# A change to a kernel

A Trainium2 kernel in Tile for eight cores. Each change is traced through the code before it is run; then its result is given, and at the end why.

## The inputs

From the reference program:

~~~python
D_MODEL = 2048
BATCH = 1
SEQ = 256
DEPTH = 1
CHUNK = 64
N_LEFT_CHUNKS = 8
BAND = (N_LEFT_CHUNKS + 1) * CHUNK
ATT_WIDTH = D_MODEL // 2
ATT_HEADS = 8
ATT_HEAD_DIM = ATT_WIDTH // ATT_HEADS
MAX_REL = 128
REL_SIZE = 2 * MAX_REL + 1
GRN_WIDTH = D_MODEL - ATT_WIDTH
GRN_HEADS = 8
GRN_KEY_DIM = GRN_WIDTH // GRN_HEADS
GRN_VAL_DIM = GRN_WIDTH // GRN_HEADS
MIX_WIDTH = ATT_WIDTH + GRN_WIDTH
IN_COLS = 3 * ATT_WIDTH + 4 * GRN_WIDTH
D_FF = -(-8 * D_MODEL // (3 * 256)) * 256
EPS = 1e-6
kernel_name = "hybrid_chunk_attn_hgrn2_block"
_drawn_inputs = setup_float32
def setup_float32(seed: int = 0) -> dict:
    key = jax.random.key(0)
    ks = jax.random.split(key, 16)
    f32 = jnp.float32
    x = jax.random.normal(ks[0], (BATCH, SEQ, D_MODEL), f32)
    norm1_gain = 1.0 + 0.02 * jax.random.normal(ks[1], (DEPTH, D_MODEL), f32)
    w_in = jax.random.normal(ks[2], (DEPTH, D_MODEL, IN_COLS), f32) * D_MODEL ** -0.5
    rel_bias = 0.1 * jax.random.normal(ks[3], (DEPTH, ATT_HEADS, REL_SIZE), f32)
    lower_bounds = 0.1 * jax.random.normal(ks[4], (DEPTH + 1, GRN_WIDTH), f32)
    grn_norm_gain = 1.0 + 0.02 * jax.random.normal(ks[5], (DEPTH, GRN_VAL_DIM), f32)
    attn_out_gain = 1.0 + 0.02 * jax.random.normal(ks[6], (DEPTH, ATT_WIDTH), f32)
    w_out = jax.random.normal(ks[7], (DEPTH, MIX_WIDTH, D_MODEL), f32) * MIX_WIDTH ** -0.5
    norm2_gain = 1.0 + 0.02 * jax.random.normal(ks[8], (DEPTH, D_MODEL), f32)
    w_gate = jax.random.normal(ks[9], (DEPTH, D_MODEL, D_FF), f32) * D_MODEL ** -0.5
    w_up = jax.random.normal(ks[10], (DEPTH, D_MODEL, D_FF), f32) * D_MODEL ** -0.5
    w_down = jax.random.normal(ks[11], (DEPTH, D_FF, D_MODEL), f32) * D_FF ** -0.5
    final_gain = 1.0 + 0.02 * jax.random.normal(ks[12], (D_MODEL,), f32)
    return {"x": x, "norm1_gain": norm1_gain, "w_in": w_in, "rel_bias": rel_bias,
            "lower_bounds": lower_bounds, "grn_norm_gain": grn_norm_gain,
            "attn_out_gain": attn_out_gain, "w_out": w_out, "norm2_gain": norm2_gain,
            "w_gate": w_gate, "w_up": w_up, "w_down": w_down, "final_gain": final_gain}
def setup_float32(seed=0):
    import zlib
    import numpy as np
    out = dict(_drawn_inputs(seed))
    spreads = {}
    factors = {'lower_bounds': 8.0,
     'grn_norm_gain': 6.814,
     'attn_out_gain': 4.566,
     'norm2_gain': 4.718,
     'final_gain': 2.903}
    for name, (base, spread) in spreads.items():
        noise = np.random.default_rng([zlib.crc32(name.encode()), seed]).standard_normal(out[name].shape)
        drawn = base * np.exp(spread * noise) if base else spread * noise
        out[name] = __import__('jax').numpy.asarray(drawn.astype(out[name].dtype))
    for name, factor in factors.items():
        out[name] = (out[name] * factor).astype(out[name].dtype)
    return out
def setup_inputs():
    return {k: jnp.asarray(v).astype(jnp.bfloat16) for k, v in setup_float32(0).items()}
~~~

## The kernel

This version passes the check below.

~~~python
import concourse.bass as bass
from concourse import mybir
BF = mybir.dt.bfloat16
F32 = mybir.dt.float32
U8 = mybir.dt.uint8
ACT = mybir.ActivationFunctionType
ALU = mybir.AluOpType
AXX = mybir.AxisListType.X
EPS = 1e-6
G8 = [list(range(8))]
A8 = ("core_a", "core_b", "hbm")
SCALE = 128 ** -0.5
SYNC = mybir.DependencyInfo(mybir.DependencyClass.Sync, mybir.DependencyReason.DATA)
def input_shard_spec():
    return {
        "rel_bias": (None, A8, None),
        "lower_bounds": (None, A8),
        "attn_out_gain": (None, A8),
        "w_out": (None, None, A8),
        "norm2_gain": (None, A8),
        "w_gate": (None, None, A8),
        "w_up": (None, None, A8),
        "w_down": (None, None, A8),
        "final_gain": (A8,),
    }
def kernel(tc, ins, outs):
    nc = tc.nc
    with tc.sbuf_pool(name="sb", bufs=1) as sb:
        with tc.manual_schedule():
            _body(tc, nc, ins, outs, sb)
def _body(tc, nc, ins, outs, sb):
    early = tc.psum_pool(name="ps", bufs=8)
    pp = early.__enter__()
    def bank(dt=F32):
        return pp.tile([128, 512 if dt == F32 else 1024], dt, name="bank", tag="bank")
    def T(name, shape, dt=BF, tag=None):
        return sb.tile(shape, dt, name=name, **({"tag": tag} if tag else {}))
    V, A, P, PE, SP = nc.vector, nc.scalar, nc.gpsimd, nc.tensor, nc.sync
    wm = T("wm", [128, 512])
    V.memset(wm[:].bitcast(F32), 0.0)
    def warm(n):
        wb = bank()
        for _ in range(n):
            PE.matmul(wb[:], lhsT=wm[:, 0:128], rhs=wm[:], start=True, stop=True)
    warm(5)
    inflight = []
    def load(out, in_, depth=4, after=(), eng=SP):
        i_ = eng.dma_start(out=out, in_=in_).ins
        deps = [d for d in after]
        if depth and len(inflight) >= depth:
            deps.append(inflight[-depth])
        for d in deps:
            tc.add_manual_dep(i_, d.name, SYNC, reason="load pacing")
        inflight.append(i_)
        return i_
    x = ins["x"][0]
    xs = T("xs", [128, 2, 2048])
    xsf = xs[:].rearrange("p h c -> p (h c)")
    xv = x.rearrange("(h p) c -> p h c", p=128)
    for c in range(4):
        load(xs[:, :, c * 512:(c + 1) * 512], xv[:, :, c * 512:(c + 1) * 512], depth=0)
    pid = SP.partition_id()
    par = pid % 2
    pr = pid // 2
    wv = ins["w_in"][0].rearrange("(k p) c -> p k c", p=128)
    winb = T("winb", [128, 3, 16, 256])
    win = [winb[:, r] for r in range(3)]
    wg_own = T("wgown", [128, 16, 128])
    tbase = [4096 - par * 1024, par * 1024, 5120 - par * 3072]
    qoff = [((pr + 3 - r) % 4) * 256 for r in range(3)]
    col = [SP.snap(tbase[r] + qoff[r]) for r in range(3)]
    gcol = SP.snap(pid * 128 + 6144)
    owncol = SP.snap(pid * 256)
    def load_win(r, k0, k1, **kw):
        load(win[r][:, k0:k1, :], wv[:, k0:k1, bass.ds(col[r], 256)], **kw)
    A.preload_act_table_set("natural_log_exp_and_others")
    g1r = T("g1r", [16, 128])
    A.dma_start(out=g1r[:], in_=ins["norm1_gain"][0].rearrange("(k p) -> k p", p=128))
    apid = A.partition_id()
    acol = A.snap((4096 - (apid % 2) * 1024) + ((apid // 2 + 3) % 4) * 256)
    for c in range(4):
        load(win[0][:, 4 * c:4 * c + 4, :], wv[:, 4 * c:4 * c + 4, bass.ds(acol, 256)], depth=0, eng=A)
    identf = T("identf", [128, 128], F32)
    P.memset(identf[:], 0.0)
    P.affine_select(out=identf[:], in_=identf[:], compare_op=ALU.not_equal, fill=1.0, base=0,
                    pattern=[[-1, 128]], channel_multiplier=1)
    ident = T("ident", [128, 128])
    V.tensor_copy(ident[:], identf[:])
    rext = nc.dram_tensor("rext", [512], BF)
    rb = ins["rel_bias"][0]
    P.dma_start(out=rext[0:257].rearrange("(o c) -> o c", o=1), in_=rb[0:1, 0:257])
    P.dma_start(out=rext[257:512].rearrange("(c o) -> c o", o=1), in_=rb[0:1, 256:257].broadcast_to([255, 1]))
    lbr = T("lbr", [128, 2])
    P.dma_start(out=lbr[:], in_=ins["lower_bounds"].rearrange("r p -> p r"))
    gn = T("gn", [128, 1])
    P.dma_start(out=gn[:], in_=ins["grn_norm_gain"].rearrange("o p -> p o"))
    ag = T("ag", [128, 1])
    P.dma_start(out=ag[:], in_=ins["attn_out_gain"].rearrange("o p -> p o"))
    g2 = T("g2", [128, 2])
    P.dma_start(out=g2[:], in_=ins["norm2_gain"][0].rearrange("(b p) -> p b", p=128))
    fg = T("fg", [128, 256])
    P.dma_start(out=fg[:], in_=ins["final_gain"][:].rearrange("(o c) -> o c", o=1).broadcast_to([128, 256]))
    anti = T("anti", [128, 128])
    P.memset(anti[:], 0.0)
    P.affine_select(out=anti[:], in_=anti[:], compare_op=ALU.not_equal, fill=1.0, base=-127,
                    pattern=[[1, 128]], channel_multiplier=1)
    cmf = T("cmf", [128, 128], F32)
    P.memset(cmf[:], 1.0)
    P.affine_select(out=cmf[:], in_=cmf[:], compare_op=ALU.is_ge, fill=0.0, base=0,
                    pattern=[[1, 128]], channel_multiplier=-1)
    ones = T("ones", [128, 128])
    V.memset(ones[:], 1.0)
    ones8 = T("ones8", [8, 128], F32)
    V.memset(ones8[:], 1.0)
    epsb = T("epsb", [128, 1], F32)
    V.memset(epsb[:], EPS)
    g1p = bank(BF)
    PE.transpose(g1p[:, 0:16], g1r[:], ident[0:16, 0:16])
    g1 = T("g1", [128, 16], F32)
    V.tensor_copy(g1[:], g1p[:, 0:16])
    sndb = T("sndb", [128, 3, 8, 256])
    rcvb = T("rcvb", [128, 3072], F32)
    snd = [sndb[:, 0], sndb[:, 0], sndb[:, 1]]
    rcv2 = [rcvb[:, 1024 * r:1024 * r + 1024].bitcast(BF).rearrange("p (s t) -> p s t", s=8) for r in range(2)]
    rcv = [rcv2[0], rcv2[0], rcv2[1]]
    for r in (0, 2):
        P.memset(snd[r].rearrange("p s t -> p (s t)").bitcast(F32), 0.0)
    hk = T("hk", [128, 2, 128])
    for b in range(2):
        src = rext[1 + 128 * b:1 + 128 * b + 128]
        P.dma_start(out=hk[:, b, :], in_=bass.AP(tensor=src.tensor, offset=src.offset, ap=[[1, 128], [1, 128]]))
    def rsqrt_mean(out, in_, n, tmp):
        p = out.shape[0]
        A.activation(tmp, in_, ACT.Ln, bias=epsb[0:p, :], scale=1.0 / n)
        A.activation(out, tmp, ACT.Exp, scale=-0.5)
    vpid = V.partition_id()
    vpr = vpid // 2
    vq = [V.snap(((vpr + 3 - r) % 4) * 2) for r in range(3)]
    ppid = P.partition_id()
    pp1 = P.snap(((ppid // 2 + 2) % 4) * 2)
    vp = [V.snap(((vpr + r + 1) % 4) * 2) for r in range(3)]
    xt = T("xt", [128, 16, 256])
    xo = T("xo", [128, 2, 2, 128], F32)
    junk = xo[:, 0].rearrange("p b t -> p (b t)").bitcast(BF)
    loc = [None] + [T(f"loc{r}", [128, 2, 256]) for r in (1, 2)]
    mx = [T(f"mx{h}", [128, 2, 128]) for h in range(2)]
    mall = [T(f"mall{h}", [128, 8, 2, 128]) for h in range(2)]
    sa = [T(f"sa{h}", [1, 128], F32) for h in range(2)]
    saall = [T(f"saall{h}", [8, 128], F32) for h in range(2)]
    x2g = [T(f"x2g{h}", [128, 2, 128]) for h in range(2)]
    h2b = T("h2b", [128, 2, 8, 2, 128])
    h2 = [h2b[:, h] for h in range(2)]
    sx = [T(f"sx{h}", [1, 128], F32) for h in range(2)]
    sxall = [T(f"sxall{h}", [8, 128], F32) for h in range(2)]
    sndf = sndb[:].rearrange("p r s t -> p (r s t)")
    ff = [sndf[:, 768 * h:768 * h + 768].rearrange("p (n t) -> p n t", n=6) for h in range(2)]
    gsb, slb, usb = [sndf[:, 1536 * i:1536 * i + 1536].bitcast(F32).rearrange("p (n t) -> p n t", n=6)
                     for i in (1, 2, 3)]
    fall = [T(f"fall{h}", [128, 8, 5, 128]) for h in range(2)]
    fall5 = [mall[0][0:64, 4 * h:4 * h + 4].rearrange("p r s t -> p (r s t)").rearrange("p (r t) -> p r t", r=8)
             for h in range(2)]
    fin = [T(f"fin{h}", [128, 129], F32) for h in range(2)]
    finall = [rcvb[:, 1032 * h:1032 * h + 1032].rearrange("p (r c) -> p r c", r=8) for h in range(2)]
    wo = T("wo", [128, 16, 256])
    wov = ins["w_out"][0].rearrange("(k p) c -> p k c", p=128)
    wgu = T("wgu", [128, 16, 2, 704])
    gv = ins["w_gate"][0].rearrange("(k p) c -> p k c", p=128)
    uv = ins["w_up"][0].rearrange("(k p) c -> p k c", p=128)
    wl = xsf[:, 0:2048].rearrange("p (k c) -> p k c", k=16)
    wd = winb[:].rearrange("p r k c -> p (r k c)").rearrange("p (r b c) -> p r b c", r=8, b=6)
    dv = ins["w_down"][0].rearrange("(r q) c -> r q c", q=704)
    def load_gu(c0, c1, **kw):
        for c in range(c0, c1):
            load(wgu[:, 2 * c:2 * c + 2, 0, :], gv[:, 2 * c:2 * c + 2, :], **kw)
            load(wgu[:, 2 * c:2 * c + 2, 1, :], uv[:, 2 * c:2 * c + 2, :])
    shared = [t[:] for t in [rcvb] + mall + saall + [h2b] + sxall + fall]
    with tc.collective(replica_groups=G8, shared_outs=shared, sems=17) as cc:
        sems = list(cc.sems)
        def send(dst, src, pattern="R p f -> S p R f", a2a=False):
            s = sems.pop(0)
            kw = {"rearrange": pattern} if a2a else {"repeat": pattern}
            inc = cc.remote_dma_broadcast_einops(dst, src, remote_sem=s, **kw)
            return (s, inc, dst)
        def recv(tok):
            cc.wait_inc(tok[0], tok[1], acquire=[tok[2]])
        ss1 = T("ss1", [128, 2, 4], F32)
        pj = [None] * 3
        def proj(r, k0, k1):
            if k0 == 0:
                pj[r] = bank()
            for k in range(k0, k1):
                for b in range(2):
                    PE.matmul(pj[r][:, b * 256:(b + 1) * 256], lhsT=win[r][:, k, b * 128:(b + 1) * 128],
                              rhs=xt[:, k, :], start=(k == 0 and b == 0), stop=(k == 15), skip_group_check=True)
        for c in range(4):
            pt = bank(BF)
            ptv = pt[:].rearrange("p (k h t) -> p k h t", k=4, h=2)
            for k in range(4):
                for h in range(2):
                    cc_ = (4 * c + k) * 128
                    PE.transpose(ptv[:, k, h, :], xs[:, h, cc_:cc_ + 128], ident[:])
            V.tensor_tensor(xt[:, 4 * c:4 * c + 3, :], pt[:, 0:768].rearrange("p (k t) -> p k t", k=3),
                            g1[:, 4 * c:4 * c + 3].unsqueeze(2).broadcast_to([128, 3, 256]), op=ALU.mult)
            A.activation(xt[:, 4 * c + 3, :], pt[:, 768:1024], ACT.Copy, scale=g1[:, 4 * c + 3:4 * c + 4])
            for h in range(2):
                A.activation(junk, xs[:, h, c * 512:(c + 1) * 512], ACT.Square, accum_out=ss1[:, h, c:c + 1])
        proj(0, 0, 16)
        def evac(r):
            src = pj[r][:].rearrange("p (b t) -> p b t", b=2)
            return V.tensor_copy(snd[r][:, bass.ds(vq[r], 2), :], src)
        for r in (1, 2):
            for c in range(4):
                load_win(r, 4 * c, 4 * c + 4)
        evac(0)
        s1 = T("s1", [128, 2], F32)
        V.tensor_reduce(s1[:], ss1[:], axis=AXX, op=ALU.add)
        rs1 = T("rs1", [128, 2], F32)
        s1t = T("s1t", [128, 2], F32)
        rsqrt_mean(rs1[:], s1[:], 2048, s1t[:])
        mq = T("mq", [1, 128])
        V.memset(mq[:], 0.0)
        V.memset(mq[:, 0:64], 1.0)
        mk = T("mk", [1, 128])
        V.memset(mk[:], 0.0)
        V.memset(mk[:, 64:128], -1e30)
        cm = T("cm", [128, 256], U8)
        for h in range(2):
            V.tensor_copy(cm[:, 128 * h:128 * h + 128], cmf[:])
            V.memset(cm[0:64, 128 * h + 64:128 * h + 128], 0)
        cmask = T("cmask", [128, 256], F32)
        V.memset(cmask[:], 1.0)
        for c in range(4):
            V.memset(cmask[:, 64 * c:64 * c + 1], 0.0)
        at = T("at", [128, 2, 128])
        V.memset(at[:], 0.0)
        lbe = T("lbe", [128, 4], F32)
        V.tensor_tensor(lbe[:, 0:1], lbr[:, 1:2], lbr[:, 0:1], op=ALU.subtract)
        A.activation(lbe[:, 0:1], lbe[:, 0:1], ACT.Exp)
        V.tensor_scalar(lbe[:, 0:1], lbe[:, 0:1], 1.0, None, op0=ALU.add)
        V.reciprocal(lbe[:, 1:2], lbe[:, 0:1])
        V.tensor_scalar(lbe[:, 2:3], lbe[:, 1:2], -1.0, 1.0, op0=ALU.mult, op1=ALU.add)
        gnf = T("gnf", [128, 1], F32)
        V.tensor_copy(gnf[:], gn[:])
        agf = T("agf", [128, 1], F32)
        V.tensor_copy(agf[:], ag[:])
        g2f = T("g2f", [128, 2], F32)
        V.tensor_copy(g2f[:], g2[:])
        proj(1, 0, 8)
        proj(1, 8, 16)
        rbp = bank()
        for h in range(2):
            PE.matmul(rbp[:, h * 128:(h + 1) * 128], lhsT=rs1[:, h:h + 1].broadcast_to([128, 128]),
                      rhs=identf[:], start=True, stop=True)
        rbc = T("rbc", [128, 256], F32)
        A.copy(rbc[:], rbp[:, 0:256])
        rbq = T("rbq", [128, 256], F32)
        P.tensor_scalar(rbq[:], rbc[:], SCALE, None, op0=ALU.mult)
        e1 = evac(1)
        a0 = send(rcv[0], snd[0], "R p S f -> S p R f", a2a=True)
        load_wg = lambda c, **kw: load(wg_own[:, 4 * c:4 * c + 4, :], wv[:, 4 * c:4 * c + 4, bass.ds(gcol, 128)], **kw)
        xown_s = T("xown_s", [128, 2, 256])
        for c in range(4):
            load_wg(c, after=[e1.ins] if c == 0 else [])
        load(xown_s[:], xv[:, :, bass.ds(owncol, 256)])
        proj(2, 0, 16)
        f32t = lambda i: xsf[:, 512 * i:512 * i + 512].bitcast(F32)
        fs, ft, kt, lf, qs, enb, qf = [f32t(i) for i in range(7)]
        recv(a0)
        fq, qr = [sndf[:, 4096 + 1024 * i:5120 + 1024 * i].bitcast(F32).rearrange("p (s t) -> p s t", s=2) for i in range(2)]
        rb2 = rbc[:].unsqueeze(1).broadcast_to([128, 2, 256])
        V.tensor_tensor(qr, rcv[0][:, bass.ds(vp[0], 2), :], rb2, op=ALU.mult)
        V.tensor_scalar(fq, qr, -40.0, None, op0=ALU.max)
        e2 = evac(2)
        for i, b_ in enumerate((rbq, rbc)):
            P.tensor_tensor(loc[1][:, i, :], rcv[1][:, bass.ds(pp1 + i, 1), :].rearrange("p o t -> p (o t)"), b_[:], op=ALU.mult)
        a2 = send(rcv[2], snd[2], "R p S f -> S p R f", a2a=True)
        qa, ka = loc[1][:, 0, :], loc[1][:, 1, :]
        A.activation(fs, fq[:, 0, :], ACT.Exp, scale=-1.0)
        A.activation(fs, fs, ACT.Ln, bias=1.0)
        A.activation(fs, fs, ACT.Exp, scale=-1.0)
        V.tensor_scalar(ft, fs, lbe[:, 2:3], lbe[:, 1:2], op0=ALU.mult, op1=ALU.add)
        A.activation(qs, fq[:, 1, :], ACT.Exp, scale=-1.0)
        A.activation(lf, ft, ACT.Ln)
        A.activation(qs, qs, ACT.Ln, bias=1.0)
        A.activation(qs, qs, ACT.Exp, scale=-1.0)
        P.tensor_scalar(kt, ft, -1.0, 1.0, op0=ALU.mult, op1=ALU.add)
        P.tensor_tensor(qf, qr[:, 1, :], qs, op=ALU.mult)
        for c in (2, 3, 0, 1):
            load(wo[:, 4 * c:4 * c + 4, :], wov[:, 4 * c:4 * c + 4, :], after=[e2.ins] if c == 2 else [])
        load(wgu[:, 0:2, 0, :], gv[:, 0:2, :])
        pp2 = PE.snap(((PE.partition_id() // 2 + 3) % 4) * 2)
        scs, nms = [], []
        for h in range(2):
            sc = bank()
            for kb in range(h + 1):
                o = sc[:, kb * 128:(kb + 1) * 128]
                PE.matmul(o, lhsT=qa[:, h * 128:(h + 1) * 128], rhs=ka[:, kb * 128:(kb + 1) * 128],
                          start=True, stop=False)
                PE.matmul(o, lhsT=hk[:, h - kb, :], rhs=anti[:], start=False, stop=(kb != h))
                if kb == h:
                    PE.matmul(o, lhsT=mq[:], rhs=mk[:], start=False, stop=True)
            nm = T(f"nm{h}", [128, 1], F32)
            V.tensor_reduce(nm[:], sc[:, 0:128 * (h + 1)], axis=AXX, op=ALU.max, negate=True)
            scs.append(sc)
            nms.append(nm)
        gp = bank()
        for k in range(16):
            PE.matmul(gp[:, 0:256], lhsT=wg_own[:, k, :], rhs=xt[:, k, :], start=(k == 0), stop=(k == 15))
        pe_, rsum, rinv, pbs, pts = [], [], [], [], []
        for h in range(2):
            nk = 128 * (h + 1)
            pe_.append(T(f"pe{h}", [128, nk], F32))
            rsum.append(T(f"rsum{h}", [128, 1], F32))
            rinv.append(T(f"rinv{h}", [128, 1], F32))
            pbs.append(T(f"pb{h}", [128, nk]))
            pts.append(T(f"pt{h}", [128, nk]))
        def softexp(h):
            A.activation(pe_[h][:], scs[h][:, 0:128 * (h + 1)], ACT.Exp, bias=nms[h][:], accum_out=rsum[h][:])
        def softnorm(h):
            V.reciprocal(rinv[h][:], rsum[h][:])
            V.tensor_scalar(pbs[h][:], pe_[h][:], rinv[h][:], None, op0=ALU.mult)
        def soft_t(h):
            ptp = bank(BF)
            for kb in range(h + 1):
                PE.transpose(ptp[:, kb * 128:(kb + 1) * 128], pbs[h][:, kb * 128:(kb + 1) * 128], ident[:])
            A.copy(pts[h][:], ptp[:, 0:128 * (h + 1)])
        bt = T("bt", [128, 256], F32)
        V.tensor_tensor_scan(bt[:], cmask[:], lf, 0.0, op0=ALU.mult, op1=ALU.add)
        gr = T("gr", [128, 256], F32)
        gc = T("gc", [128, 256], F32)
        gsg = T("gsg", [128, 256], F32)
        sg = T("sg", [128, 256], F32)
        softexp(0)
        V.tensor_tensor(gr[:], gp[:, 0:256], rbc[:], op=ALU.mult)
        P.tensor_scalar(gc[:], gr[:], -40.0, None, op0=ALU.max)
        softnorm(0)
        eb = T("eb", [128, 256], F32)
        A.activation(enb, bt[:], ACT.Exp, scale=-1.0)
        A.activation(eb[:], bt[:], ACT.Exp)
        kd = T("kd", [128, 256])
        V.tensor_tensor(kd[:], kt, enb, op=ALU.mult)
        kl = T("kl", [128, 256])
        ebl = eb[:].rearrange("p (c t) -> p c t", c=4)[:, :, 63:64]
        V.tensor_tensor(kl[:].rearrange("p (c t) -> p c t", c=4), kd[:].rearrange("p (c t) -> p c t", c=4),
                        ebl.broadcast_to([128, 4, 64]), op=ALU.mult)
        qd = T("qd", [128, 256])
        V.tensor_tensor(qd[:], qf, eb[:], op=ALU.mult)
        softexp(1)
        recv(a2)
        vtp = bank(BF)
        for i in range(2):
            for h in range(2):
                PE.transpose(vtp[:, (2 * i + h) * 128:(2 * i + h + 1) * 128],
                             rcv[2][:, bass.ds(pp2 + i, 1), h * 128:(h + 1) * 128].rearrange("p o t -> p (o t)"), ident[:])
        vt = T("vt", [128, 2, 2, 128])
        vtv = vtp[:, 0:512].rearrange("p (a b c) -> p a b c", a=2, b=2)
        for h in range(2):
            A.activation(vt[:, :, h, :], vtv[:, :, h, :], ACT.Copy, scale=rs1[:, h:h + 1])
        vi, va = vt[:, 0], vt[:, 1]
        soft_t(0)
        klp = bank(BF)
        for h in range(2):
            PE.transpose(klp[:, h * 128:(h + 1) * 128], kl[:, h * 128:(h + 1) * 128], ident[:])
        klt = T("klt", [128, 2, 128])
        V.tensor_copy(klt[:].rearrange("p h k -> p (h k)"), klp[:, 0:256])
        aps = bank()
        for h in range(2):
            PE.matmul(aps[:, h * 128:(h + 1) * 128], lhsT=kd[:, h * 128:(h + 1) * 128], rhs=qd[:, h * 128:(h + 1) * 128],
                      start=True, stop=True)
        V.copy_predicated(at[:].rearrange("p h t -> p (h t)"), cm[:], aps[:, 0:256])
        up = [bank() for _ in range(2)]
        ub = lambda c: up[c % 2][:, (c // 2) * 128:(c // 2) * 128 + 128]
        for c in range(3):
            lo = 64 * (c % 2)
            PE.matmul(ub(c), lhsT=klt[lo:lo + 64, c // 2, :], rhs=vi[lo:lo + 64, c // 2, :],
                      start=True, stop=True)
        stb = [T(f"stb{c}", [128, 128]) for c in range(3)]
        stf0 = T("stf0", [128, 128], F32)
        stf1 = T("stf1", [128, 128], F32)
        sts = [None] + stb
        sqa = [T(f"sqa{h}", [128, 128]) for h in range(2)]
        sqo = [T(f"sqo{h}", [128, 128]) for h in range(2)]
        osg = [T(f"osg{h}", [128, 128], F32) for h in range(2)]
        rso = [T(f"rso{h}", [128, 128], F32) for h in range(2)]
        rst = [T(f"rst{h}", [128, 128], F32) for h in range(2)]
        V.tensor_copy(stb[0][:], ub(0))
        A.activation(gsg[:], gc[:], ACT.Exp, scale=-1.0)
        A.activation(gsg[:], gsg[:], ACT.Ln, bias=1.0)
        A.activation(gsg[:], gsg[:], ACT.Exp, scale=-1.0)
        for h in range(2):
            hs = slice(128 * h, 128 * h + 128)
            P.tensor_tensor(sg[:, hs], gr[:, hs], gsg[:, hs], op=ALU.mult)
        softnorm(1)
        V.tensor_copy(stf0[:], ub(0))
        V.scalar_tensor_tensor(stf1[:], in0=stf0[:], scalar=eb[:, 127:128], in1=ub(1), op0=ALU.mult, op1=ALU.add)
        oa, og = [], []
        def out_rec(h):
            o = bank()
            PE.matmul(o[:, 0:128], lhsT=vi[:, h, :], rhs=at[:, h, :], start=True, stop=False)
            if h == 0:
                PE.matmul(o[:, 64:128], lhsT=sts[1][:], rhs=qd[:, 64:128], start=False, stop=True)
            else:
                PE.matmul(o[:, 0:64], lhsT=sts[2][:], rhs=qd[:, 128:192], start=False, stop=False)
                PE.matmul(o[:, 64:128], lhsT=sts[3][:], rhs=qd[:, 192:256], start=False, stop=True)
            og.append(o)
            A.activation(sqo[h][:], o[:, 0:128], ACT.Square)
            sso = bank()
            PE.matmul(sso[:, 0:128], lhsT=ones[:], rhs=sqo[h][:], start=True, stop=True)
            return sso
        def out_att(h):
            o = bank()
            for kb in range(h + 1):
                PE.matmul(o[:, 0:128], lhsT=va[:, kb, :], rhs=pts[h][:, kb * 128:(kb + 1) * 128],
                          start=(kb == 0), stop=(kb == h))
            oa.append(o)
            A.activation(sqa[h][:], o[:, 0:128], ACT.Square)
            V.tensor_scalar(mx[h][:, 0, :], o[:, 0:128], agf[:], None, op0=ALU.mult)
        def att_sq(h):
            o = bank()
            PE.matmul(o[0:1, 0:128], lhsT=ones[:, 0:1], rhs=sqa[h][:], start=True, stop=True)
            V.tensor_copy(sa[h][:], o[0:1, 0:128])
        a_sa, a_mx = [], []
        def finish_mix(h, sso):
            rsqrt_mean(rso[h][:], sso[:, 0:128], 128, rst[h][:])
            V.tensor_tensor(osg[h][:], og[h][:, 0:128], sg[:, h * 128:(h + 1) * 128], op=ALU.mult)
            att_sq(h)
            a_sa.append(send(saall[h][:], sa[h][:], "R p f -> S (R p) f"))
            m = V.scalar_tensor_tensor(mx[h][:, 1, :], in0=osg[h][:], scalar=gnf[:], in1=rso[h][:],
                                       op0=ALU.mult, op1=ALU.mult)
            a_mx.append(send(mall[h][:].rearrange("p r a t -> p r (a t)"), mx[h][:].rearrange("p a t -> p (a t)")))
            return m
        out_att(0)
        sso0 = out_rec(0)
        m0 = finish_mix(0, sso0)
        V.scalar_tensor_tensor(stb[2][:], in0=stf1[:], scalar=eb[:, 191:192], in1=ub(2), op0=ALU.mult, op1=ALU.add)
        V.tensor_copy(stb[1][:], stf1[:])
        soft_t(1)
        sso1 = out_rec(1)
        out_att(1)
        m1 = finish_mix(1, sso1)
        pxo = bank(BF)
        for h in range(2):
            for b in range(2):
                PE.transpose(pxo[:, (2 * h + b) * 128:(2 * h + b + 1) * 128],
                             xown_s[:, h, b * 128:(b + 1) * 128], ident[:])
        V.tensor_copy(xo[:].rearrange("p a b t -> p (a b t)"), pxo[:, 0:512])
        warm(7)
        gu = [(c, s_) for c in range(8) for s_ in (0, 1)]
        def load_gu2(n, **kw):
            for _ in range(n):
                c, s_ = gu.pop(0)
                load(wgu[:, 2 * c:2 * c + 2, s_, :], (gv, uv)[s_][:, 2 * c:2 * c + 2, :], **kw)
                kw.pop("after", None)
        gu.pop(0)
        load_gu2(3, after=[m1.ins])
        x2b, a_h2, a_sx, rrs = [], [], [], []
        for h in range(2):
            recv(a_mx[h])
            yv = [bank()[:, 0:256].rearrange("p (b t) -> p b t", b=2) for _ in range(2)]
            for s in (1, 0):
                for b in range(2):
                    for r in range(8):
                        PE.matmul(yv[s][:, b, :], lhsT=wo[:, 8 * s + r, b * 128:(b + 1) * 128],
                                  rhs=mall[h][:, r, s, :], start=(r == 0), stop=(r == 7))
                if s == 1:
                    recv(a_sa[h])
                    rp = bank()
                    PE.matmul(rp[:, 0:128], lhsT=ones8[:], rhs=saall[h][:], start=True, stop=True)
                    rr = T(f"rr{h}", [128, 2, 128], F32, tag="rr")
                    V.tensor_tensor(rr[:], yv[1], xo[:, h], op=ALU.add)
                    rrg = T(f"rrg{h}", [128, 2, 128], F32, tag="rrg")
                    V.tensor_tensor(rrg[:], rr[:], g2f[:].unsqueeze(2).broadcast_to([128, 2, 128]), op=ALU.mult)
            ra = T(f"ra{h}", [128, 128], F32)
            rat = T(f"rat{h}", [128, 128], F32)
            rsqrt_mean(ra[:], rp[:, 0:128], 1024, rat[:])
            ta = T(f"ta{h}", [128, 2, 128], F32, tag="ta")
            V.tensor_tensor(ta[:], yv[0], ra[:].unsqueeze(1).broadcast_to([128, 2, 128]), op=ALU.mult)
            for b in range(2):
                xg = V.scalar_tensor_tensor(x2g[h][:, b, :], in0=ta[:, b, :], scalar=g2f[:, b:b + 1], in1=rrg[:, b, :],
                                            op0=ALU.mult, op1=ALU.add)
            a_h2.append(send(h2[h].rearrange("p r a t -> p r (a t)"), x2g[h][:].rearrange("p a t -> p (a t)")))
            x2 = T(f"x2{h}", [128, 2, 128])
            V.tensor_tensor(x2[:], ta[:], rr[:], op=ALU.add)
            load_gu2(1 if h == 0 else 11, after=[xg.ins])
            sqx = T(f"sqx{h}", [128, 2, 128])
            A.activation(sqx[:], x2[:], ACT.Square)
            if h == 0:
                warm(1)
            ssx = bank()
            for b in range(2):
                PE.matmul(ssx[0:1, 0:128], lhsT=ones[:, 0:1], rhs=sqx[:, b, :], start=(b == 0), stop=(b == 1))
            V.tensor_copy(sx[h][:], ssx[0:1, 0:128])
            a_sx.append(send(sxall[h][:], sx[h][:], "R p f -> S (R p) f"))
            x2b.append(x2)
        for c in range(8):
            V.tensor_copy(wl[:, 2 * c:2 * c + 2, :].rearrange("p k (s f) -> p k s f", s=2),
                          wgu[:, 2 * c:2 * c + 2, :, 640:704])
        for r in range(8):
            load(wd[:, r, 0:5, :], dv[r, 0:640, :].rearrange("(b p) c -> p b c", p=128))
        load(wd[0:64, :, 5, :], dv[:, 640:704, :].rearrange("r p c -> p r c"))
        r2s = [T(f"r2{h}", [128, 128], F32) for h in range(2)]
        r2t = T("r2t", [128, 128], F32)
        def rstd2(h):
            recv(a_sx[h])
            rp = bank()
            PE.matmul(rp[:, 0:128], lhsT=ones8[:], rhs=sxall[h][:], start=True, stop=True)
            rsqrt_mean(r2s[h][:], rp[:, 0:128], 2048, r2t[:])
        def glu(h, gp_, up_, np_, f0, n):
            rb_ = r2s[h][0:np_, :].unsqueeze(1).broadcast_to([np_, n, 128])
            gs, sl, us = [t_[0:np_, f0:f0 + n, :] for t_ in (gsb, slb, usb)]
            V.tensor_tensor(gs, gp_.rearrange("p (n t) -> p n t", n=n), rb_, op=ALU.mult)
            A.activation(sl, gs, ACT.Silu)
            V.tensor_tensor(us, up_.rearrange("p (n t) -> p n t", n=n), rb_, op=ALU.mult)
            V.tensor_tensor(ff[h][0:np_, f0:f0 + n, :], us, sl, op=ALU.mult)
        def wcol(i, k):
            if i == 10:
                return wl[:, k, :]
            return wgu[:, k, i % 2, 128 * (i // 2):128 * (i // 2) + 128]
        a_ff, a_f5 = [], []
        def send_ff(h):
            a_ff.append(send(fall[h][:].rearrange("p r a t -> p r (a t)"), ff[h][:, 0:5, :].rearrange("p a t -> p (a t)")))
        def send_f5(h):
            a_f5.append(send(fall5[h], ff[h][0:64, 5, :]))
        early.__exit__(None, None, None)
        late = tc.psum_pool(name="ps2", bufs=1)
        pp = late.__enter__()
        bank = lambda: pp.tile([128, 512], F32, name="misc", tag="misc", bufs=2)
        bk = [pp.tile([128, 512], F32, name=f"fb{j}") for j in range(6)]
        order = (10, 8, 9, 0, 1, 2, 3, 4, 5, 6, 7)
        KB = 6
        def up_mm(i, k, h):
            c = (i % 2) * 256 + 128 * h
            PE.matmul(bk[i // 2][:, c:c + 128], lhsT=wcol(i, k), rhs=h2b[:, h, k // 2, k % 2, :],
                      start=(k == 0 and i % 2 == 0 and h == 0), stop=(k == 15), skip_group_check=True)
        for h in range(2):
            recv(a_h2[h])
            for k in range(KB):
                for i in range(10):
                    up_mm(i, k, h)
        for h in range(2):
            rstd2(h)
        A.preload_act_table_set("silu_and_others")
        for k in range(KB, 16):
            if k == 12:
                for kk in range(KB):
                    for h in range(2):
                        up_mm(10, kk, h)
            for i in order:
                if i == 10 and k < 12:
                    continue
                up_mm(i, k, 0)
            if k == 12:
                for kk in range(KB, 12):
                    up_mm(10, kk, 0)
        def blk(i, h, p0=0, p1=128):
            c = (i % 2) * 256 + 128 * h
            return bk[i // 2][p0:p1, c:c + 128]
        def glu_blk(h, j):
            if j == 5:
                glu(h, blk(10, h, 0, 64), blk(10, h, 64, 128), 64, 5, 1)
                send_f5(h)
            else:
                glu(h, blk(2 * j, h), blk(2 * j + 1, h), 128, j, 1)
        for j in (5, 4, 0, 1, 2, 3):
            glu_blk(0, j)
        send_ff(0)
        for j in (5, 4, 0, 1, 2, 3):
            for i in ((10,) if j == 5 else (2 * j, 2 * j + 1)):
                for k in range(KB, 16):
                    up_mm(i, k, 1)
            glu_blk(1, j)
        A.preload_act_table_set("natural_log_exp_and_others")
        send_ff(1)
        for h in range(2):
            yd = bank()
            o = yd[:, 0:256]
            for b in range(2):
                PE.matmul(yd[:, b * 128:(b + 1) * 128], lhsT=x2b[h][:, b, :], rhs=ident[:], start=(b == 0), stop=False,
                          skip_group_check=True)
            recv(a_f5[h])
            for r in range(8):
                PE.matmul(o, lhsT=fall5[h][:, r, :], rhs=wd[0:64, r, 5, :], start=False, stop=False,
                          skip_group_check=True)
            recv(a_ff[h])
            for r in range(8):
                for b in range(5):
                    PE.matmul(o, lhsT=fall[h][:, r, b, :], rhs=wd[:, r, b, :], start=False, stop=(r == 7 and b == 4),
                              skip_group_check=True)
            jk = T(f"jk{h}", [128, 256], F32, tag="jk")
            A.activation(jk[:], o, ACT.Square, accum_out=fin[h][:, 128:129])
            V.tensor_tensor(fin[h][:, 0:128].bitcast(BF), o, fg[:], op=ALU.mult)
            a_fin = send(finall[h], fin[h][:])
            recv(a_fin)
            sf = T(f"sf{h}", [128, 1], F32)
            V.tensor_reduce(sf[:], finall[h][:, :, 128:129].rearrange("p r o -> p (r o)"), axis=AXX, op=ALU.add)
            rf = T(f"rf{h}", [128, 1], F32)
            rft = T(f"rft{h}", [128, 1], F32)
            rsqrt_mean(rf[:], sf[:], 2048, rft[:])
            yo_ = xs[:, h, :].rearrange("p (r c) -> p r c", r=8)
            V.tensor_scalar(yo_, finall[h][:, :, 0:128].bitcast(BF), rf[:], None, op0=ALU.mult)
            SP.dma_start(out=outs[0][0, h * 128:(h + 1) * 128, :], in_=xs[:, h, :])
        late.__exit__(None, None, None)
~~~

## The check

Each version is built for the chip and then run in the instruction-level simulator with its race detector on. The run must end, and the outputs must be finite and agree with the reference within bounds. A version can fail by a data race, a semaphore race, a deadlock, NaN or inf, wrong values, a read of memory that it has not written, or a refusal by the build. The simulator fills memory that was never written with NaN and refuses most reads of bytes that still belong to an earlier tile. Tile gives a tile its slot at its first write; tiles of one tag take their slots in the order in which the code first writes them, while other ready work may be reordered; a deadlock over slots is found when the kernel is built. The race detector takes semaphore waits and drains, with what follows from them, as order. Queue order serves between TensorE's matmuls and transposes, except in the row-tile case below; on another engine it does not order a compute instruction's write after an earlier compute instruction's read, whatever the distance. It also counts as data races, when nothing orders them, two engines on one PSUM bank and 32-partition quadrant, reads included; two matmuls from different row tiles of one tiling mode into one bank and quadrant; and two Pool instructions in which different Q7 cores both read or both write the same 16 partitions, the cores being counted from each operand's start partition. A wait on an engine's compute instruction covers its earlier compute instructions. Most reads of SBUF or PSUM bytes last written under another tensor's name are refused, padding included.

## Change 1, to the kernel above

~~~diff
--- before.py
+++ after.py
@@ -29,17 +29,22 @@
         with tc.manual_schedule():
             _body(tc, nc, ins, outs, sb)
 def _body(tc, nc, ins, outs, sb):
-    early = tc.psum_pool(name="ps", bufs=8)
-    pp = early.__enter__()
-    def bank(dt=F32):
-        return pp.tile([128, 512 if dt == F32 else 1024], dt, name="bank", tag="bank")
+    with tc.psum_pool(name="ps", bufs=1) as pp:
+        _stages(tc, nc, ins, outs, sb, pp)
+def _stages(tc, nc, ins, outs, sb, pp):
+    turn = [0, 8]
+    def bank(dt=F32, j=None):
+        if j is None:
+            j = 7 - turn[0] % turn[1]
+            turn[0] += 1
+        return pp.tile([128, 512 if dt == F32 else 1024], dt, name=f"bank{j}", tag=f"bank{j}")
     def T(name, shape, dt=BF, tag=None):
         return sb.tile(shape, dt, name=name, **({"tag": tag} if tag else {}))
     V, A, P, PE, SP = nc.vector, nc.scalar, nc.gpsimd, nc.tensor, nc.sync
     wm = T("wm", [128, 512])
     V.memset(wm[:].bitcast(F32), 0.0)
-    def warm(n):
-        wb = bank()
+    def warm(n, wj=None):
+        wb = bank(j=wj)
         for _ in range(n):
             PE.matmul(wb[:], lhsT=wm[:, 0:128], rhs=wm[:], start=True, stop=True)
     warm(5)
@@ -287,9 +292,10 @@
         P.tensor_tensor(qf, qr[:, 1, :], qs, op=ALU.mult)
         for c in (2, 3, 0, 1):
             load(wo[:, 4 * c:4 * c + 4, :], wov[:, 4 * c:4 * c + 4, :], after=[e2.ins] if c == 2 else [])
-        load(wgu[:, 0:2, 0, :], gv[:, 0:2, :])
+        load_gu(0, 1)
         pp2 = PE.snap(((PE.partition_id() // 2 + 3) % 4) * 2)
         scs, nms = [], []
+        turn[1] = 7
         for h in range(2):
             sc = bank()
             for kb in range(h + 1):
@@ -306,6 +312,11 @@
         gp = bank()
         for k in range(16):
             PE.matmul(gp[:, 0:256], lhsT=wg_own[:, k, :], rhs=xt[:, k, :], start=(k == 0), stop=(k == 15))
+        pxo = bank(BF, 0)
+        for h in range(2):
+            for b in range(2):
+                PE.transpose(pxo[:, (2 * h + b) * 128:(2 * h + b + 1) * 128],
+                             xown_s[:, h, b * 128:(b + 1) * 128], ident[:])
         pe_, rsum, rinv, pbs, pts = [], [], [], [], []
         for h in range(2):
             nk = 128 * (h + 1)
@@ -435,63 +446,65 @@
         V.scalar_tensor_tensor(stb[2][:], in0=stf1[:], scalar=eb[:, 191:192], in1=ub(2), op0=ALU.mult, op1=ALU.add)
         V.tensor_copy(stb[1][:], stf1[:])
         soft_t(1)
+        A.copy(xo[:].rearrange("p a b t -> p (a b t)"), pxo[:, 0:512])
+        warm(3)
         sso1 = out_rec(1)
         out_att(1)
         m1 = finish_mix(1, sso1)
-        pxo = bank(BF)
-        for h in range(2):
-            for b in range(2):
-                PE.transpose(pxo[:, (2 * h + b) * 128:(2 * h + b + 1) * 128],
-                             xown_s[:, h, b * 128:(b + 1) * 128], ident[:])
-        V.tensor_copy(xo[:].rearrange("p a b t -> p (a b t)"), pxo[:, 0:512])
-        warm(7)
+        warm(1)
         gu = [(c, s_) for c in range(8) for s_ in (0, 1)]
         def load_gu2(n, **kw):
             for _ in range(n):
                 c, s_ = gu.pop(0)
                 load(wgu[:, 2 * c:2 * c + 2, s_, :], (gv, uv)[s_][:, 2 * c:2 * c + 2, :], **kw)
                 kw.pop("after", None)
-        gu.pop(0)
-        load_gu2(3, after=[m1.ins])
+        gu.pop(0), gu.pop(0)
+        load_gu2(1, after=[m0.ins])
         x2b, a_h2, a_sx, rrs = [], [], [], []
-        for h in range(2):
+        sqx = [T(f"sqx{h}", [128, 2, 128]) for h in range(2)]
+        def sum_x2(h, j):
+            ssx = bank(j=j)
+            for b in range(2):
+                PE.matmul(ssx[0:1, 0:128], lhsT=ones[:, 0:1], rhs=sqx[h][:, b, :], start=(b == 0), stop=(b == 1))
+            V.tensor_copy(sx[h][:], ssx[0:1, 0:128])
+            a_sx.append(send(sxall[h][:], sx[h][:], "R p f -> S (R p) f"))
+        for h in range(2):
+            jb = 5 * h
+            recv(a_sa[h])
+            rp = bank(j=jb)
+            PE.matmul(rp[:, 0:128], lhsT=ones8[:], rhs=saall[h][:], start=True, stop=True)
+            ra = T(f"ra{h}", [128, 128], F32)
+            rat = T(f"rat{h}", [128, 128], F32)
+            rag = T(f"rag{h}", [128, 2, 128], F32, tag="rag")
+            rsqrt_mean(ra[:], rp[:, 0:128], 1024, rat[:])
+            for b in range(2):
+                A.activation(rag[:, b, :], ra[:], ACT.Copy, scale=g2f[:, b:b + 1])
             recv(a_mx[h])
-            yv = [bank()[:, 0:256].rearrange("p (b t) -> p b t", b=2) for _ in range(2)]
-            for s in (1, 0):
+            yv = [bank(j=jb + 1 + s_)[:, 0:256].rearrange("p (b t) -> p b t", b=2) for s_ in range(2)]
+            for s_ in (1, 0):
                 for b in range(2):
                     for r in range(8):
-                        PE.matmul(yv[s][:, b, :], lhsT=wo[:, 8 * s + r, b * 128:(b + 1) * 128],
-                                  rhs=mall[h][:, r, s, :], start=(r == 0), stop=(r == 7))
-                if s == 1:
-                    recv(a_sa[h])
-                    rp = bank()
-                    PE.matmul(rp[:, 0:128], lhsT=ones8[:], rhs=saall[h][:], start=True, stop=True)
+                        PE.matmul(yv[s_][:, b, :], lhsT=wo[:, 8 * s_ + r, b * 128:(b + 1) * 128],
+                                  rhs=mall[h][:, r, s_, :], start=(r == 0), stop=(r == 7))
+                if s_ == 1:
                     rr = T(f"rr{h}", [128, 2, 128], F32, tag="rr")
                     V.tensor_tensor(rr[:], yv[1], xo[:, h], op=ALU.add)
                     rrg = T(f"rrg{h}", [128, 2, 128], F32, tag="rrg")
                     V.tensor_tensor(rrg[:], rr[:], g2f[:].unsqueeze(2).broadcast_to([128, 2, 128]), op=ALU.mult)
-            ra = T(f"ra{h}", [128, 128], F32)
-            rat = T(f"rat{h}", [128, 128], F32)
-            rsqrt_mean(ra[:], rp[:, 0:128], 1024, rat[:])
+            tag_ = T(f"tag{h}", [128, 2, 128], F32, tag="tag")
+            V.tensor_tensor(tag_[:], yv[0], rag[:], op=ALU.mult)
+            xg = V.tensor_tensor(x2g[h][:], tag_[:], rrg[:], op=ALU.add)
+            a_h2.append(send(h2[h].rearrange("p r a t -> p r (a t)"), x2g[h][:].rearrange("p a t -> p (a t)")))
             ta = T(f"ta{h}", [128, 2, 128], F32, tag="ta")
             V.tensor_tensor(ta[:], yv[0], ra[:].unsqueeze(1).broadcast_to([128, 2, 128]), op=ALU.mult)
-            for b in range(2):
-                xg = V.scalar_tensor_tensor(x2g[h][:, b, :], in0=ta[:, b, :], scalar=g2f[:, b:b + 1], in1=rrg[:, b, :],
-                                            op0=ALU.mult, op1=ALU.add)
-            a_h2.append(send(h2[h].rearrange("p r a t -> p r (a t)"), x2g[h][:].rearrange("p a t -> p (a t)")))
             x2 = T(f"x2{h}", [128, 2, 128])
             V.tensor_tensor(x2[:], ta[:], rr[:], op=ALU.add)
-            load_gu2(1 if h == 0 else 11, after=[xg.ins])
-            sqx = T(f"sqx{h}", [128, 2, 128])
-            A.activation(sqx[:], x2[:], ACT.Square)
+            load_gu2(1 if h == 0 else 12, after=[xg.ins])
+            A.activation(sqx[h][:], x2[:], ACT.Square)
+            x2b.append(x2)
+            warm(3, wj=4)
             if h == 0:
-                warm(1)
-            ssx = bank()
-            for b in range(2):
-                PE.matmul(ssx[0:1, 0:128], lhsT=ones[:, 0:1], rhs=sqx[:, b, :], start=(b == 0), stop=(b == 1))
-            V.tensor_copy(sx[h][:], ssx[0:1, 0:128])
-            a_sx.append(send(sxall[h][:], sx[h][:], "R p f -> S (R p) f"))
-            x2b.append(x2)
+                sum_x2(0, 3)
         for c in range(8):
             V.tensor_copy(wl[:, 2 * c:2 * c + 2, :].rearrange("p k (s f) -> p k s f", s=2),
                           wgu[:, 2 * c:2 * c + 2, :, 640:704])
@@ -521,11 +534,8 @@
             a_ff.append(send(fall[h][:].rearrange("p r a t -> p r (a t)"), ff[h][:, 0:5, :].rearrange("p a t -> p (a t)")))
         def send_f5(h):
             a_f5.append(send(fall5[h], ff[h][0:64, 5, :]))
-        early.__exit__(None, None, None)
-        late = tc.psum_pool(name="ps2", bufs=1)
-        pp = late.__enter__()
-        bank = lambda: pp.tile([128, 512], F32, name="misc", tag="misc", bufs=2)
-        bk = [pp.tile([128, 512], F32, name=f"fb{j}") for j in range(6)]
+        turn[1] = 2
+        bk = [bank(j=j) for j in range(5)]
         order = (10, 8, 9, 0, 1, 2, 3, 4, 5, 6, 7)
         KB = 6
         def up_mm(i, k, h):
@@ -537,6 +547,9 @@
             for k in range(KB):
                 for i in range(10):
                     up_mm(i, k, h)
+                if h == 0 and k == 1:
+                    sum_x2(1, 5)
+        bk.append(bank(j=5))
         for h in range(2):
             rstd2(h)
         A.preload_act_table_set("silu_and_others")
@@ -599,4 +612,3 @@
             yo_ = xs[:, h, :].rearrange("p (r c) -> p r c", r=8)
             V.tensor_scalar(yo_, finall[h][:, :, 0:128].bitcast(BF), rf[:], None, op0=ALU.mult)
             SP.dma_start(out=outs[0][0, h * 128:(h + 1) * 128, :], in_=xs[:, h, :])
-        late.__exit__(None, None, None)
~~~

### Trace

1. Hunks in order.
 - Pools: one PSUM pool with tags `bank0`..`bank7`, `bufs=1` each, replaces an 8-deep tag `bank` and the later `ps2` pool. `turn` picks the bank and `warm` can name one.
 - `load_gu(0, 1)` loads both halves of wgu chunk 0.
 - `turn[1] = 7` keeps bank 0 out of the rotation, and `pxo` takes bank 0 early.
 - `A.copy` fills `xo`, with `warm(3)` after it and `warm(1)` replacing `warm(7)`.
 - The `load_gu2` counts change.
 - The x2 stage gains `rag` and `tag_`, receives `a_sa` first, and moves the x2 sum into `sum_x2`.
 - `bk` becomes banks 0..4, with bank 5 appended later; `sum_x2(1, 5)` sits inside the up loop.
 - The late pool's exit goes.

2. Does the rotation ever ask for a bank whose last reader comes later in program order? With modulus 8: warm 7, g1p 6, pt 5,4,3,2, pj0 1, pj1 0, rbp 7, pj2 6, leaving turn at 10. With modulus 7: sc0 gives 7-10%7=4, sc1 3, gp 2, vtp 1, soft_t(0) 7, klp 6, aps 5, up[0] 4, up[1] 3, out_att(0) 2, out_rec(0) 1, sso0 7, att_sq(0) 6, soft_t(1) 5, warm(3) 4, out_rec(1) 3, sso1 2, out_att(1) 1, att_sq(1) 7, warm(1) 6. Turn ends at 30.

3. Prior readers of the reused banks. Bank 0: pxo follows pj1, read by `evac(1)`. Bank 4: up[0] follows sc0, read by the reduce and `softexp(0)`; warm(3) follows up[0], whose last reader is the `stb[2]` instruction, written before `soft_t(1)`. Bank 3: up[1] follows sc1, read by `softexp(1)`; out_rec(1) follows up[1], read into `stf1`. Bank 1: out_att(1) follows og[0], read by `osg[0]` in `finish_mix(0)`. Bank 2: sso1 follows oa[0], read by the Square and `mx[0]`. Bank 7: att_sq(1) follows sso0, read by Ln. Bank 6: warm(1) follows att_sq(0), copied to `sa[0]`. Every reader stands earlier, so no cycle over slots arises here.

4. The x2 stage. For h=0, rp is bank 0 after pxo's `A.copy`; yv[0] is bank 1 after oa[1]'s reads; yv[1] is bank 2 after sso1's Ln. The warm goes to bank 4 after another warm, and ssx to bank 3 after `osg[1]`. For h=1, rp is bank 5 after the `pts[1]` copy, with yv in 6 (unread warm) and 7 (read into `sa[1]`). All of these releases lie behind.

5. The up stage. `bk[0..4]` follow rp0, yv, ssx0 and the warm. `sum_x2(1,5)` follows rp1, and `bk.append(bank(j=5))` is created after it, with its first write at k=12. Before that, `up_mm` runs only i=0..9, so `bk[i // 2]` indexes 0..4 of five entries. `turn[1] = 2` gives rstd2 banks 7 and 6 (turns 30, 31) and yd banks 7 and 6 (turns 32, 33). Those follow yv of h=1, then rp. Each closes on an earlier read.

6. Could a bank be hit by two engines, or by two row tiles? Each tile owns a bank, and releases order successive tiles. The K=64 state matmuls keep `ub = up[c % 2]`: c=0,2 (rows 0) in bank 4, c=1 (rows 64) in bank 3. The Trainium skill's warning about different row tiles in one bank and quadrant is thus met by the parity; reuse after them waits for Vector reads.

7. Does moving `sum_x2(1)` create a cross-core cycle? Its PE work follows `recv(a_h2[0])`, which needs every core's first x2g send, issued back in the h=0 pass. Its Vector copy now follows the eight `wl` copies, which wait for wgu loads gated by the local `xg` and pacing. None needs `a_sx`. The consumer `rstd2(1)` comes later. No cycle.

8. Remote writes into reused memory: `fall5` lies in `mall[0]`. A peer sends f5 after glu, which needs `r2s[0]`, hence `recv(a_sx[0])`. This core's `sx[0]` send depends on sqx, x2, ta and yv[0], whose matmuls come last over `mall[0]`. That covers both halves of fall5. Sends still number 2+4+4+4+2=16 against `sems=17`, and `a_sx` still fills in order 0, 1.

9. Loads: gu has 16 entries. Two are dropped, then 1+1+12 are taken, exactly 16, and the dropped pair is loaded by `load_gu(0, 1)`. All wgu bytes read by `wl` are written.

10. New operands. `rag` is a Copy with a per-partition fp32 scale into SBUF. `tag_` has one PSUM input (yv[0]) and one SBUF input. `xg` adds two SBUF tensors into bf16. `A.copy` reads bf16 PSUM and writes fp32 `xo`, 512 columns each. The algebra is yv0·(ra·g2)+rr·g2, as before. `junk` is a view of `xo`, so name and dependency stay with one tensor. `xown_s` is loaded before the moved transposes. `rag` and `tag_` share one slot across h; the second `rag` waits for the first `tag_` multiply, already issued on Vector.

11. SBUF, bytes per partition with 32-byte padding.
 - wm to epsb: 1024+8192+24576+4096+256+512+256+128+512+256+512+256+512+32 = 41120.
 - g1, sndb, rcvb, hk, xt, xo, loc: 64+12288+12288+512+8192+2048+2048, reaching 78560.
 - mx, mall, sa, saall, x2g, h2b, sx, sxall, fall, fin: 1024+8192+1024+1024+1024+8192+1024+1024+20480+1088, reaching 122656.
 - wo and wgu: 8192+45056, reaching 175904.
 - ss1 to xown_s: 128+512+256+1024+512+128+2048+1024, reaching 181536.
 - nm to pt: 64+1536+128+768+768, reaching 184800.
 - bt to klt: 5120+1024+1536+1024+512, reaching 194016.
 - State, norm and square tiles: 768+1024+1024+3072, reaching 199904.
 - rr, rrg, ra, rat, ta, x2, sqx: 7×1024, reaching 207072.
 - r2s, r2t, jk and small: 1536+1024+192, reaching 209824.
 The new `rag` and `tag` add 2048, giving 211872. The skill's usable figure is about 208 KiB, leaving about 1,000. It fits, narrowly. PSUM takes eight 2 KiB tags, exactly 16 KiB.

12. Accumulation: `bk[0..4]` still start at k=0, i even, h=0, and `sum_x2(1)` writes bank 5 alone, so no group's bits are cleared midway. The later group 10 in bank 5 opens with its own start.

13. No fault was found. The riskiest new access is the bank 5 handover from `sum_x2(1, 5)` to group 10; it closes on `V.tensor_copy(sx[h][:], ssx[0:1, 0:128])` preceding the first write of `bk[5]`. What remains is the narrow SBUF margin, where an unseen reservation could bring a refusal. The forecast is a pass.

Verdict before the run: it passes the check (chance of passing: 85 in 100).

### Result

The version passed the check.

## Why change 1 passed

A near version deadlocked:

~~~text
concourse.bass_interp.DeadlockException: Deadlock detected!
Tile bank2_564 (needed by I-565, InstMatmult from kernel.py::409) is waiting for a slot of tag 'bank2' (without tag= or offset=, a tile's tag is its name) of pool 'ps' (bufs=1); all of that tag's slots are held by bank2_473.
If the tiles on a line above must be live at the same time, raise bufs= for their tag or give some of them another tag.
Core 0, ins I-566, InstMatmult from kernel.py::411 deadlocked waiting for instruction I-565, InstMatmult from kernel.py::409 to start in instruction I-566
[cut]
~~~

From that version to this one:

~~~diff
--- before.py
+++ after.py
@@ -296,4 +296,5 @@
         pp2 = PE.snap(((PE.partition_id() // 2 + 3) % 4) * 2)
         scs, nms = [], []
+        turn[1] = 7
         for h in range(2):
             sc = bank()
@@ -312,5 +313,5 @@
         for k in range(16):
             PE.matmul(gp[:, 0:256], lhsT=wg_own[:, k, :], rhs=xt[:, k, :], start=(k == 0), stop=(k == 15))
-        pxo = bank(BF)
+        pxo = bank(BF, 0)
         for h in range(2):
             for b in range(2):
~~~

The easiest place to break was `pxo`: its transposes now run after `gp`, but its only reader, `A.copy(xo[:]...`, comes after `soft_t(1)`. Its bank therefore stays held across all banks drawn in between. `turn[1] = 7` makes `7 - turn[0] % turn[1]` yield only 7 to 1, and `pxo = bank(BF, 0)` takes the bank left out. Bank 0 is next asked for by `rp` at h=0, after that copy.

In the near version the modulus stayed 8 and `pxo` drew from the rotation: sc0 5, sc1 4, `gp` 3, `pxo` 2, then vtp 1, soft_t(0) 0, klp 7, aps 6, up 5 and 4, out_att(0) 3, out_rec(0) 2. The message says `bank2_564`, needed by a matmult, waits on `bank2_473`. By these draws that is `out_rec(0)`'s `o` waiting on `pxo`; counted from the hunk headers, lines 409 and 411 are `out_rec`'s first matmul and the one under `if h == 0:`. The copy that would release it stands behind ScalarE's `A.activation(sqo[h][:], o[:, 0:128], ACT.Square)`, which needs that `o`.

The rule comes from the message: a `bufs=1` tag must be released before its next tile. The queue cycle comes from the code, which stands under `with tc.manual_schedule():`.

On a chip. No chip run of this version is shown, and a pass in the simulator leaves that open.

The trace in hindsight. The forecast was right. Steps 2 to 5 decided it: step 2 walks the modulus-7 rotation, and step 4 puts `rp` on bank 0 after `pxo`'s copy. Recounted, the draws run from turn 10 (bank 4) to turn 29 (bank 6) and none gives bank 0. The 16 sends, 16 wgu halves and 211872 SBUF bytes also recount. Step 13 names the bank 5 handover as riskiest, while the near version broke at `pxo`, whose ScalarE order no step spells out. The pass settles the doubt about an unseen SBUF reservation.

To carry over. When a tile's write is moved earlier but its read stays late, recount which tiles draw that bank in between, and check that its releasing read does not queue behind work that needs the same bank.
